# A change to a kernel

A Trainium2 kernel in raw Bass. Each change is traced through the code before it is run; then its result is given, and at the end why.

## The inputs

From the reference program:

~~~python
D_MODEL = 1024
BATCH = 1
SEQ = 256
DEPTH = 2
N_MIXERS = 3
N_ATTN_LAYERS = len(range(0, DEPTH, N_MIXERS))
N_CONV_LAYERS = len(range(1, DEPTH, N_MIXERS))
N_SGU_LAYERS = len(range(2, DEPTH, N_MIXERS))
ATTN_HEADS = 8
ATTN_HEAD_DIM = D_MODEL // (2 * ATTN_HEADS)
Q_BLOCK = 128
REL_BUCKETS = 32
REL_MAX_DIST = 128
CONV_WIDTH = 3
SGU_CHUNK = 128
SGU_GROUPS = 8
SGU_GROUP_DIM = D_MODEL // SGU_GROUPS
PEER_HEADS = 8
PEER_NKEYS = 128
PEER_EXPERTS = PEER_NKEYS * PEER_NKEYS
PEER_KEY_DIM = 256
PEER_HALF = PEER_KEY_DIM // 2
PEER_TOPK = 16
PEER_TOKEN_BLOCK = 128
EPS = 1e-6
kernel_name = "hybrid_diffattn_shortconv_gmlp_peer"
F32 = jnp.float32
_drawn_inputs = setup_inputs
def setup_inputs(seed: int = 0) -> dict:
    key = jax.random.key(seed)
    ks = iter(jax.random.split(key, 32))
    D = D_MODEL
    NA, NC, NS = N_ATTN_LAYERS, N_CONV_LAYERS, N_SGU_LAYERS
    DH = ATTN_HEAD_DIM
    def nrm(shape, scale):
        return jax.random.normal(next(ks), shape, F32) * scale
    return {
        "x": nrm((BATCH, SEQ, D), 1.0),
        "rel_bias": nrm((REL_BUCKETS, ATTN_HEADS), 0.5),
        "norm_mix": 1.0 + nrm((DEPTH, D), 0.02),
        "norm_ffn": 1.0 + nrm((DEPTH, D), 0.02),
        "attn_w_qkv": nrm((NA, D, 3 * D), D ** -0.5),
        "attn_q_gain": 1.0 + nrm((NA, DH), 0.02),
        "attn_k_gain": 1.0 + nrm((NA, DH), 0.02),
        "attn_lam_q1": nrm((NA, DH), 0.1),
        "attn_lam_k1": nrm((NA, DH), 0.1),
        "attn_lam_q2": nrm((NA, DH), 0.1),
        "attn_lam_k2": nrm((NA, DH), 0.1),
        "attn_sub_gain": 1.0 + nrm((NA, 2 * DH), 0.02),
        "attn_w_o": nrm((NA, D, D), D ** -0.5),
        "conv_w_in": nrm((NC, D, 3 * D), D ** -0.5),
        "conv_w": nrm((NC, CONV_WIDTH, D), CONV_WIDTH ** -0.5),
        "conv_w_out": nrm((NC, D, D), D ** -0.5),
        "sgu_w_in": nrm((NS, D, 2 * D), D ** -0.5),
        "sgu_v_gain": 1.0 + nrm((NS, D), 0.02),
        "sgu_w_s": nrm((NS, SGU_GROUPS, SGU_CHUNK, SGU_CHUNK), SGU_CHUNK ** -0.5),
        "sgu_b_s": 1.0 + nrm((NS, SGU_GROUPS, SGU_CHUNK), 0.02),
        "sgu_w_out": nrm((NS, D, D), D ** -0.5),
        "peer_w_q": nrm((DEPTH, D, PEER_HEADS * PEER_KEY_DIM), D ** -0.5),
        "peer_keys": nrm((DEPTH, PEER_HEADS, 2, PEER_NKEYS, PEER_HALF), PEER_HALF ** -0.5),
        "peer_u": nrm((DEPTH, PEER_EXPERTS, D), D ** -0.5),
        "peer_v": nrm((DEPTH, PEER_EXPERTS, D), 0.25),
    }
def setup_inputs(seed=0):
    import zlib
    import numpy as np
    out = dict(_drawn_inputs(seed))
    spreads = {}
    factors = {'attn_lam_q2': 2.799, 'attn_lam_k2': 5.201, 'attn_lam_k1': 2.87}
    for name, (base, spread) in spreads.items():
        noise = np.random.default_rng([zlib.crc32(name.encode()), seed]).standard_normal(out[name].shape)
        drawn = base * np.exp(spread * noise) if base else spread * noise
        out[name] = __import__('jax').numpy.asarray(drawn.astype(out[name].dtype))
    for name, factor in factors.items():
        out[name] = (out[name] * factor).astype(out[name].dtype)
    return out
~~~

## The kernel

This version passes the check below. Parts that the changes do not touch are left out, as marked.

~~~python
import math
from contextlib import ExitStack
import numpy as np
import concourse.bass as bass
from concourse import mybir
F32 = mybir.dt.float32
U32 = mybir.dt.uint32
ALU = mybir.AluOpType
ACT = mybir.ActivationFunctionType
AX = mybir.AxisListType
P = 128
D = 1024
SEQ = 256
DEPTH = 2
# ... lines 15 to 19 left out
PH = 8
TOPK = 16
NKEYS = 128
EXPERTS = NKEYS * NKEYS
SLOTS = PH * TOPK
RING = 8
SPLIT = 2
WINDOWS = DEPTH * (SEQ // P)
ALL = WINDOWS * SLOTS
CHUNK = 512
EPS = 1e-6
LAM_INIT = 0.8 - 0.6 * math.exp(-0.3 * 0)
LOW = -3.0e38
MASKED = -1.0e30
def bucket_of_distance():
    dist = P + np.arange(P)[:, None] - np.arange(SEQ)[None, :]
    n = np.maximum(dist, 0)
    exact = BUCKETS // 2
    nf = np.maximum(n, 1).astype(np.float32)
    large = exact + (np.log(nf / exact) / math.log(MAX_DIST / exact) * (BUCKETS - exact)).astype(np.int32)
    row = np.where(n < exact, n, np.minimum(large, BUCKETS - 1))
    return np.where(dist < 0, BUCKETS, row)
CONSTS = {}
for _name, _size in (("ident", P), ("iota", TOPK), ("gain_mix", DEPTH * KT), ("gain_ffn", DEPTH * KT), ("qk_gain", 2),
                     ("sub_gain", 1), ("taps", 3 * KT), ("lam", 4 * DH)):
    CONSTS[_name] = (sum(size for _, size in CONSTS.values()), _size)
CONST_COLUMNS = sum(size for _, size in CONSTS.values())
def steady_of(n):
    start = (n - 1) * SLOTS
    return {name: start + at for name, at in AT[n].items()}
AT = (
    {},
    dict(q0=12, k0=28, q1=31, k1=58,
         logits0=30, bias0=31, max0=35, exp0=36, diff0=40, turn0=43, values0=47,
         logits1=60, bias1=61, max1=65, exp1=66, diff1=71, turn1=74, values1=78,
         norm0=58, norm1=80, gain=54, y0=62, y1=86, out00=72, out10=83, out01=88, out11=92, h0=92, f0=94, h1=96, f1=98, scale=97,
         wq0=98, wq1=106, wq2=114, wq3=122),
    dict(x=2, in2=6, in4=16, in3=26, in5=36, in0=46, in1=56, z0=25, z1=45, turn_z0=27, turn_z1=47, turn_g0=57, turn_g1=67,
         conv0=38, conv1=50, gain=67, times0=60, times1=69, out00=70, out10=75, out01=79, out11=83, h0=83, f0=85, h1=87, f1=89,
         scale=88, wq0=92, wq1=106, wq2=161, wq3=188),
    dict(x=2, in3=6, in5=15, in2=24, in4=42, in0=51, in1=69, z0=51, z1=25, turn_z0=53, turn_z1=27, turn_g0=62, turn_g1=80,
         conv0=61, conv1=31, gain=80, times0=68, times1=82, out00=77, out10=82, out01=87, out11=91, h0=91, f0=93, h1=95, f1=97,
         scale=96, wq0=98, wq1=108, wq2=132, wq3=156),
)
SECOND_HEAD = 0
FIRST_NORM = 8
LATE_RANK_PROJECT = {1: 0, 2: 34, 3: 59}
QUERY_ORDER = {1: (2, 3, 1, 0)}
RANK_AT = {(0, 3): 75, (1, 2): 133, (1, 3): 149}
HALF = KT // 2
RANK_PIECES = {(0, 1): 1.5, (0, 2): 1.5, (0, 3): 1.25, (1, 0): 2, (2, 0): 1.25, (2, 2): 1.15, (2, 3): 1.15, (3, 0): 1.5}
LATE_IN_PROJECT = {2: 9, 1: 17, 5: 26, 3: 43}
LATE_NORM = {2: 24, 1: 27, 3: 54}
SHARED = {(1, "in", 0), (1, "in", 4), (1, "in", 5), (1, "out", 0), (1, "wq", 0), (1, "wq", 1),
          (3, "in", 1), (3, "in", 2), (3, "in", 3), (3, "in", 5), (3, "out", 0), (3, "out", 1), (3, "wq", 1), (3, "wq", 2), (3, "wq", 3)}
PARTS = 2
DEEP = KT // PARTS
WARM = 3
def chunk_of(n, what, c):
    return QUERY_ORDER[n][c] if what == "wq" and n in QUERY_ORDER else c
def pieces(n, c):
    return RANK_PIECES.get((n, c), 1)
def ranked_at(n, c):
    if (n, c) in RANK_AT:
        return RANK_AT[n, c]
# ... lines 85 to 90 stand in the diff
        self.number = {}
    def begin(self, key):
        self.number[key] = len(self.number)
    def bank(self, key):
        return self.banks[self.number[key] % 2]
    def read_sem(self, key):
        return self.read[self.number[key] % 2]
    def written_sem(self, key):
        return self.written[self.number[key] % 2]
    def times(self, key):
        return self.number[key] // 2
def along(sides, slot):
    for side in sides:
        while side["due"] is not None and side["due"] <= slot:
            side["due"] = next(side["steps"], None)
def begun(*steps):
    return [{"steps": s, "due": 0} for s in steps]
def build(nc, consts, x_rows, x_cols, bias_rows, ffn_rows, w_qkv, w_o, conv_w_in, conv_w_out, peer_w_q, peer_keys, peer_uv, out):
    with ExitStack() as ctx:
        def sb(name, shape, dt=F32):
            return ctx.enter_context(nc.sbuf_tensor(name, shape, dt))
        def psum(name):
            return ctx.enter_context(nc.psum_tensor(name, [P, 512], F32))
        def sem(name):
            return ctx.enter_context(nc.semaphore(name))
        h = sb("h", [P, 2, D])
# ... lines 117 to 127 left out
        ring = sb("ring", [P, RING, 2 * D])
        stream = sb("stream", [P, KT * CHUNK])
        kept = sb("kept", [P, 2, KT * CHUNK])
        work = sb("work", [P, 5 * D])
        rows, scratch, kept_work = work[:, 0:3 * D], work[:, 3 * D:], work[:, D:]
        rows1 = sb("rows1", [P, 2 * D])
        spare = sb("spare", [P, KT * CHUNK])
        vrows = spare[:, 0:2 * D].rearrange("p (b d) -> p b d", b=2)
        bias = spare[:, 2 * D:].rearrange("p (h k) -> p h k", h=HEADS)
        kT = sb("kT", [P, HEADS * SEQ + 16])
        qTa = sb("qTa", [P, HEADS, P])
        yT = qTa
        xTm = [xf[:, b, :].rearrange("p (k t) -> p k t", k=KT) for b in range(2)]
        ex = rows[:, D:3 * D].rearrange("p (i k) -> p i k", i=8)
        attn = scratch[:, 0:D].rearrange("p (i k) -> p i k", i=4)
        aT = scratch[:, D:2 * D].rearrange("p (b i q) -> p b i q", b=2, i=4)
        zT = kT[:, 0:KT * (P + 2)].rearrange("p (c t) -> p c t", c=KT)
        kTh = kT[:, 0:HEADS * SEQ].rearrange("p (b h t) -> p b h t", b=2, h=HEADS)
        qT = sb("qT", [P, 4, P])
        keysT = sb("keysT", [P, 2 * PH, NKEYS])
        score = sb("score", [P, 2, 4, NKEYS])
        pick = sb("pick", [P, 4 * TOPK, TOPK])
        cand = pick[:, 0:2 * TOPK, :].rearrange("p (j a) c -> p j a c", j=2)
        top = sb("top", [P, PH, TOPK])
        top_i = sb("top_i", [P, PH, TOPK], U32)
        top_f = sb("top_f", [P, PH, TOPK])
# ... lines 154 to 159 stand in the diff
        pos_f = sb("pos_f", [P, 2, 2, TOPK])
        row_f = sb("row_f", [P, 2, 2, TOPK])
        idx_f = sb("idx_f", [P, 2, TOPK])
        idx = sb("idx", [P, 2 * SLOTS], U32)
        gates = sb("gates", [P, 2 * SLOTS])
        idx_last = sb("idx_last", [P, 2, SPLIT], U32)
        stat = sb("stat", [P, 8])
        total = sb("total", [P, 1])
        root = sb("root", [P, 8])
        root_t = sb("root_t", [P, 8])
        scale_mix = sb("scale_mix", [P, WINDOWS])
        scale_ffn = sb("scale_ffn", [P, WINDOWS])
        mx = sb("mx", [P, 2, 8])
        sums = sb("sums", [P, 2, 8])
        lam_s = sb("lam_s", [P, 2])
        neg_lam = sb("neg_lam", [P, 1])
        gains = sb("gains", [P, 2])
        dots = sb("dots", [P, RING])
        gelu = sb("gelu", [P, RING])
        weight = sb("weight", [P, RING])
        diag = sb("diag", [P, RING, P])
        acc = [psum("acc0"), psum("acc1")]
        def pool_of(name, banks=None):
            return Pool(banks or [psum(f"{name}0"), psum(f"{name}1")], [sem(f"{name}_written{i}") for i in range(2)],
                        [sem(f"{name}_read{i}") for i in range(2)])
        pp, tt, ss, ff = pool_of("pp"), pool_of("tt"), pool_of("ss"), pool_of("ff", acc)
# ... lines 186 to 194 left out
        slices_in = sem("slices_in")
        w_first_in = [sem(f"w_first_in{i}") for i in range(4)]
        w_second_in = sem("w_second_in")
        warm_ready = sem("warm_ready")
        part_in = [sem(f"part_in{i}") for i in range(PARTS)]
        part_used = sem("part_used")
        v_first_used = sem("v_first_used")
        x_scaled = sem("x_scaled")
        x1_scaled = sem("x1_scaled")
        f_column_copied = sem("f_column_copied")
        mix_scaled = sem("mix_scaled")
        ffn_scaled = sem("ffn_scaled")
        h_ready = sem("h_ready")
        h_finished = sem("h_finished")
        gains_made = sem("gains_made")
        lam_sum = sem("lam_sum")
        lam_exp = sem("lam_exp")
        q_normed = sem("q_normed")
        k_normed = sem("k_normed")
        logit_max = sem("logit_max")
        exps = sem("exps")
        attn_ready = sem("attn_ready")
        y_ready = sem("y_ready")
        yT_ready = sem("yT_ready")
        z_ready = sem("z_ready")
        score_used = sem("score_used")
# ... lines 221 to 226 stand in the diff
        gelu_done = sem("gelu_done")
        weight_ready = sem("weight_ready")
        diag_ready = sem("diag_ready")
        v_used = sem("v_used")
        acc_read = sem("acc_read")
        out_done = sem("out_done")
        dve_step = sem("dve_step")
        out_dram = out.rearrange("a (b p) d -> (a b) p d", p=P)
        uv_dram = peer_uv.rearrange("l e d -> (l e) d")
        half_dram = peer_uv.rearrange("l e (s d) -> (l e s) d", s=2)
        in_dram = [w_qkv[0], conv_w_in[0]]
        out_w_dram = [w_o[0], conv_w_out[0]]
        STREAM = 0
        places = {STREAM: stream[:, :], 6: spare[:, :], 7: kept[:, 0, :], 8: kept[:, 1, :], 9: kept_work, 10: ring[:, 6:8, :].rearrange("p r d -> p (r d)")}
        HOLES, SLICES = 11, 12
        later_keys = kT[:, HEADS * P:HEADS * SEQ]
        holes = [(yT[:, 0:4, :].rearrange("p k t -> p (k t)"), 0, 1), (yT[:, 4:KT, :].rearrange("p k t -> p (k t)"), 1, 1),
                 (later_keys, 2, 2), (rows1[:, CHUNK:4 * CHUNK], 4, 3), (vrows[:, 1, CHUNK:2 * CHUNK], 7, 1)]
        slices = [(rows1[:, CHUNK:4 * CHUNK], 0, 3), (kT[:, KT * (P + 2):KT * (P + 2) + 2 * CHUNK], 3, 2), (rows[:, CHUNK:2 * CHUNK], 5, 1),
                  (kept_slice[:, :], 6, 1), (score[:, 1, :, :].rearrange("p j k -> p (j k)"), 7, 1)]
        scattered = {place: [part[:, i * CHUNK:(i + 1) * CHUNK] for part, _, count in parts for i in range(count)]
                     for place, parts in ((HOLES, holes), (SLICES, slices))}
        for i in range(4):
            places[2 + i] = ring[:, 2 * i:2 * i + 2, :].rearrange("p r d -> p (r d)")
        loads = [(0, "in", 0, 4), (0, "in", 2, 5), (0, "in", 1, STREAM), (0, "in", 3, 3), (0, "in", 4, 2), (0, "in", 5, 7),
                 (0, "out", 0, 8), (0, "out", 1, STREAM), (0, "wq", 0, 5), (1, "in", 2, HOLES), (1, "in", 1, 9), (0, "wq", 1, STREAM)]
# ... lines 253 to 261 left out
        row_of = [FIRST_ROWS[s % RING] if s < SLOTS else LATER_ROWS[(s - SLOTS) % len(LATER_ROWS)] for s in range(ALL)]
# ... lines 263 to 306 left out
        def _(pe):
# ... lines 308 to 330 left out
            def project_part(pool, n, what, c, src, ks, columns=slice(0, CHUNK), part=""):
                width = columns.stop - columns.start
                key = (n, what + part, c)
# ... lines 334 to 390 left out
            def turn_queries(n, c, part="", js=range(2)):
                copied(pe, pp, (n, "wq" + part, c))
                transpose4((n, "qt" + part, c), tiles(query_rows(n, c), 2 * js[0], 2 * len(js)))
            def score_keys(n, c, part="", js=range(2)):
                pe.wait_ge(keys_in, 16 * (n // 2 + 1))
                copied(pe, tt, (n, "qt" + part, c))
                key = (n, "score" + part, c)
# ... lines 398 to 477 left out
            def rank(n, c, at):
                if n and c == 0:
                    for half in range(2):
                        yield at + HALF * half
                        copied(pe, tt, (n, "f", half))
                        yield from project(pp, n, "wq", c, xT, at + HALF * half, range(HALF * half, HALF * (half + 1)))
# ... lines 484 to 511 left out
            def output(n):
                at = steady_of(n)
                for half in range(2):
                    for c in range(2):
                        yield at[f"out{c}{half}"]
                        if c == 0 and n == 1:
                            copied(pe, tt, (1, "y", half))
                        elif c == 0:
                            pe.wait_ge(yT_ready, 2 * (n - 2) + half + 1)
                        yield from project(pp, n, "out", c, yT, at[f"out{c}{half}"], range(HALF * half, HALF * (half + 1)))
# ... lines 522 to 528 left out
            def gated_input(n):
# ... lines 530 to 533 left out
                for i, c in enumerate(in_order(n)):
                    for half in range(2):
                        yield at[f"in{c}"] + HALF * half
                        if i == 0:
                            copied(pe, tt, (n, "x", half))
                        yield from project(pp, n, "in", c, xTm[n % 2], at[f"in{c}"] + HALF * half, range(HALF * half, HALF * (half + 1)))
# ... lines 540 to 549 left out
            def add_expert(s):
                n, k = divmod(s, SLOTS)
# ... lines 552 to 557 left out
                for half in range(2):
                    if n and k == 0:
                        pe.wait_ge(acc_read, 2 * (n - 1) + half + 1)
                    mm = nc.tensor.matmul(acc[half][:, :], diag[:, s % RING, :], row[:, D + half * 512:D + (half + 1) * 512],
                                          start=(k == 0), stop=(k == SLOTS - 1))
                    if s == ALL - 1 and half == 0:
# ... lines 564 to 566 left out
            sides = begun(late(1), late_input(2), turn_late("q", 0), late_input(1), turn_late("k", 0), attention(0), late_input(5),
                          turn_late("q", 1), late(2), late_input(3), turn_late("k", 1), late(3), turn_mixed(0), attention(1), turn_mixed(1),
                          output(1), turn_output(1), *(experts(1, c) for c in range(4)))
            for n in (2, 3):
                sides += begun(gated_input(n), turn_gated(n), output(n), turn_output(n), *(experts(n, c) for c in range(4)))
            for s in range(ALL):
                if s > 1:
                    add_expert(s - 2)
                along(sides, s)
# ... lines 576 to 578 left out
        def _(sp):
# ... lines 580 to 597 left out
            def load_stream(n, what, c, before, previous):
                size = DEEP * CHUNK
                for part in range(PARTS):
                    if previous is not None and part < PARTS - 1:
                        sp.wait_ge(part_used, (PARTS - 1) * (before - 1) + part + 1)
                    elif previous is not None:
                        written(sp, pp, last_reader(*previous))
                    sp.dma_start(stream[:, part * size:(part + 1) * size],
                                 matrix_of(n, what, c)[:, part * size:(part + 1) * size]).then_inc(part_in[part], 16)
            def load_holes(parts, columns):
                for part, k, count in parts:
                    sp.dma_start(part, columns[:, k * CHUNK:(k + count) * CHUNK]).then_inc(holes_in, 16)
            def load_slices(columns):
                sp.wait_ge(score_used, 8)
                written(sp, tt, (1, "qt", 3))
                for part, k, count in slices:
                    sp.dma_start(part, columns[:, k * CHUNK:(k + count) * CHUNK]).then_inc(slices_in, 16)
# ... lines 615 to 619 left out
                elif place == HOLES:
                    load_holes(holes[2:], matrix_of(n, what, c))
                elif place == SLICES:
                    load_slices(matrix_of(n, what, c))
                elif (n, what, c) not in ((0, "in", 0), (0, "in", 2)):
                    if place == 9:
                        sp.wait_ge(y_ready, 2 if n == 1 else 4)
                    elif place in previous:
                        written(sp, pp, last_reader(*previous[place]))
                    elif place == 6:
                        sp.wait_ge(logit_max, 4)
                        written(sp, values_pool(1), (1, "values", 1))
                    elif place == 10:
                        sp.wait_ge(v_used, max(s for s in range(ALL) if row_of[s] in (6, 7)) + 1)
                    sp.dma_start(places[place], matrix_of(n, what, c)).then_inc(w_in[place], 16)
                if (n, what, c) == (0, "wq", 1):
                    written(sp, pp, (0, "out", 1))
                    load_holes(holes[0:2], matrix_of(1, "in", 2))
                previous[place] = n, what, c
            for b in range(2):
                for c in range(2 - b):
                    sp.wait_ge(h_finished, 2 * (2 + b) + c + 1)
                    sp.dma_start(out_dram[b][:, c * CHUNK:(c + 1) * CHUNK], h[:, b, c * CHUNK:(c + 1) * CHUNK]).then_inc(out_done, 16)
            sp.wait_ge(out_done, 64)
        @block.gpsimd
        def _(pool):
# ... lines 646 to 651 stand in the diff
                    if s < 2:
                        pool.wait_ge(idx_ready, s + 1)
                    elif s == TOPK // 2:
                        pool.wait_ge(idx_ready, 3)
                    elif k % TOPK == 0:
                        pool.wait_ge(idx_ready, s // TOPK + 3)
                    if s < RING:
                        if ring_at(s) < 2:
                            written(pool, ff, (1, "in", 4))
                        elif ring_at(s) < 4:
                            written(pool, pp, (0, "in", 3))
                        elif ring_at(s) < 6:
                            written(pool, ff, (1, "in", 0))
                        else:
                            written(pool, pp, (0, "wqb", 0))
                    else:
                        pool.wait_ge(v_used, row_before[s] + 1)
                    dst, landed, _ = slot(s)
                    at = s % (2 * SLOTS)
                    if s < ALL - SPLIT:
                        nc.gpsimd.indirect_dma_start(dst, None, uv_dram, bass.IndirectOffsetOnAxis(idx[:, at:at + 1], 0)).then_inc(landed, 16)
# ... lines 673 to 678 stand in the diff
                nc.gpsimd.indirect_dma_start(dst[:, D:], None, half_dram, bass.IndirectOffsetOnAxis(idx_last[:, 1, last:last + 1], 0)).then_inc(v_last_in[s - ALL], 16)
        @block.scalar
        def _(act):
            def copy(pool, key, dst, scale=1.0):
                written(act, pool, key)
                width = 1
                for size in dst.shape[1:]:
                    width *= size
                src = pool.bank(key)[:, 0:width]
                if len(dst.shape) == 3:
                    src = src.rearrange("p (a c) -> p a c", a=dst.shape[1])
                nc.scalar.activation(dst, src, ACT.Copy, scale=scale).then_inc(pool.read_sem(key), 1)
            def copy_scaled(key, dst, columns):
                written(act, tt, key)
                for j in range(4):
                    ins = nc.scalar.activation(dst[:, j, :], tt.bank(key)[:, j * P:(j + 1) * P], ACT.Copy, scale=columns[:, j:j + 1])
                    if j < 3 and key[0:2] == (0, "f"):
                        ins.then_inc(f_column_copied, 1)
                ins.then_inc(tt.read_sem(key), 1)
            def copy_in(pool, n, c):
                if n < 2:
                    dst = mixed_rows(n, c) if c < 4 else vrows[:, n, (c - 4) * CHUNK:(c - 3) * CHUNK]
                else:
                    dst = rows[:, 0:CHUNK]
                act.wait_ge(mix_scaled, n + 1)
                copy(pool, (n, "in", c), dst, scale_mix[:, n:n + 1])
# ... lines 705 to 727 left out
            def copy_queries(n, c, part="", js=range(2)):
                act.wait_ge(ffn_scaled, n + 1)
                dst = query_rows(n, c)[:, 256 * js[0]:256 * js[0] + 256 * len(js)]
                copy(pp, (n, "wq" + part, c), dst, scale_ffn[:, n:n + 1])
            def copy_turned(n, c, part="", js=range(2)):
                copy(tt, (n, "qt" + part, c), qT[:, 2 * js[0]:2 * js[0] + 2 * len(js), :])
            def copy_scores(n, c, part="", js=range(2)):
# ... lines 735 to 738 left out
                key = (n, "score" + part, c)
# ... lines 740 to 743 left out
            def exponential_gates(n, c, js=range(2)):
                act.wait_ge(best_ready, PH * n + 2 * c + js[-1] + 1)
                nc.scalar.activation(best_e[:, js[0]:js[-1] + 1, :], best_e[:, js[0]:js[-1] + 1, :], ACT.Exp).then_inc(best_exp, len(js))
            def front():
# ... lines 748 to 766 left out
                exponentials(0, 0, 0, 8)
                copy_qk(0, "k", 1)
                copy_in(pp, 0, 4)
                copy_attention(0, 0, 0)
                copy_values(0, 0)
                exponentials(0, 1, 0, 8)
                copy_y(0, 0)
                copy_in(pp, 0, 5)
                copy_attention(0, 1, 0)
                copy_values(0, 1)
                copy_y(0, 1)
                written(act, pp, (0, "in", 5))
                copy_f(0, 0)
                copy_f(0, 1)
                copy_queries(0, 0, "a", range(0, 1))
                copy_turned(0, 0, "a", range(0, 1))
                copy_scores(0, 0, "a", range(0, 1))
                copy_queries(0, 0, "b", range(1, 2))
                copy_turned(0, 0, "b", range(1, 2))
                copy_in(ff, 1, 0)
                copy_scores(0, 0, "b", range(1, 2))
                exponential_gates(0, 0, range(0, 1))
                copy_in(ff, 1, 4)
            def rank(n, c, at):
                yield at + 8
                copy_queries(n, c)
                yield at + 10
# ... lines 794 to 801 stand in the diff
            def late(c):
                yield from rank(0, c, LATE_RANK_PROJECT[c])
            def late_input(c):
                yield LATE_IN_PROJECT[c] + 8
                copy_in(pp, 1, c)
            def turn_late(what, c):
                yield steady_of(1)[f"{what}{c}"] + 1
                copy_qk(1, what, c)
            def attention(c):
                at = steady_of(1)
                for half in range(2):
                    yield at[f"exp{c}"] + 2 * half
                    exponentials(1, c, 4 * half, 4)
                for kb in range(2):
                    yield at[f"turn{c}"] + kb + 1
                    copy_attention(1, c, kb)
                yield at[f"values{c}"] + 1
                copy_values(1, c)
            def turn_mixed(c):
                yield steady_of(1)[f"y{c}"] + 1
                copy_y(1, c)
            def output(n):
                at = steady_of(n)
                for c in range(2):
                    yield at[f"f{c}"] + 1
                    copy_f(n, c)
# ... lines 828 to 835 left out
            def new_keys():
                yield steady_of(1)["wq3"] + 14
# ... lines 838 to 841 left out
            def gated_input(n):
                at = steady_of(n)
                for c in range(2):
                    yield at["x"] + c + 1
                    if c == 0:
                        act.wait_ge(dot_done, SLOTS * (n - 1))
# ... lines 848 to 863 left out
            def weigh(s):
                r = s % RING
                at = s % (2 * SLOTS)
# ... lines 867 to 869 left out
                nc.scalar.activation(weight[:, r:r + 1], gelu[:, r:r + 1], ACT.Copy, scale=gates[:, at:at + 1]).then_inc(weight_ready, 1)
                act.wait_ge(weight_ready, s + 1)
                if s >= RING:
                    act.wait_ge(v_used, s - RING + 1)
                nc.scalar.activation(diag[:, r, :], ident, ACT.Copy, scale=weight[:, r:r + 1]).then_inc(diag_ready, 1)
            front()
            sides = begun(second_head(), late(1), late_input(2), turn_late("q", 0), late_input(1), turn_late("k", 0), attention(0),
                          late_input(5), turn_late("q", 1), late(2), late_input(3), turn_late("k", 1), new_gain(1), late(3), turn_mixed(0),
                          attention(1), turn_mixed(1), output(1), *(experts(1, c) for c in range(4)), new_keys())
            for n in (2, 3):
                sides += begun(gated_input(n), turn_gated(n), new_gain(n), output(n), *(experts(n, c) for c in range(4)))
            for s in range(ALL):
                weigh(s)
                along(sides, s)
# ... lines 884 to 886 left out
        def _(dve):
# ... lines 888 to 1041 left out
            def ranked(n, c, part="", js=range(2)):
                copied(dve, ss, (n, "score" + part, c))
                j0, j1 = js[0], js[-1] + 1
                first, last = 4 * (c % 2) + 2 * j0, 4 * (c % 2) + 2 * j1
                yield from top16([score_of(n, c)[:, j, :] for j in range(2 * j0, 2 * j1)], [top[:, k, :] for k in range(first, last)],
                                 [top_i[:, k, :] for k in range(first, last)])
                if j1 == 2:
# ... lines 1049 to 1052 left out
                shape = [P, j1 - j0, TOPK, TOPK]
                link(nc.vector.tensor_tensor(cand[:, j0:j1, :, :], halves[:, :, 0, :].unsqueeze(3).to_broadcast(shape),
# ... lines 1055 to 1059 left out
                link(nc.vector.tensor_scalar(pos2[:, j0:j1, 0, :], pos[:, j0:j1, :], 4, None, ALU.logical_shift_right))
                link(nc.vector.tensor_scalar(pos2[:, j0:j1, 1, :], pos[:, j0:j1, :], TOPK - 1, None, ALU.bitwise_and))
                link(nc.vector.tensor_copy(pos_f[:, j0:j1, :, :], pos2[:, j0:j1, :, :]))
                yield
                picked = pos_f[:, j0:j1, :, :].rearrange("p j s k -> p (j s k)")
                hot = pick[:, 2 * TOPK * j0:2 * TOPK * j1, :]
                shape = [P, 2 * TOPK * (j1 - j0), TOPK]
                link(nc.vector.tensor_tensor(hot, picked.unsqueeze(2).to_broadcast(shape), iota.unsqueeze(1).to_broadcast(shape), ALU.is_equal))
                yield
                by_half = hot.rearrange("p (h k) a -> p h k a", k=TOPK)
                link(nc.vector.tensor_tensor(by_half, by_half, top_f[:, first:last, :].unsqueeze(2).to_broadcast([P, 2 * (j1 - j0), TOPK, TOPK]),
                                             ALU.mult))
                yield
                link(nc.vector.tensor_reduce(row_f[:, j0:j1, :, :].rearrange("p j s k -> p (j s k)"), hot, AX.X, ALU.add))
                yield
                link(nc.vector.scalar_tensor_tensor(out=idx_f[:, j0:j1, :], in0=row_f[:, j0:j1, 0, :], scalar=float(NKEYS), in1=row_f[:, j0:j1, 1, :],
                                                    op0=ALU.mult, op1=ALU.add))
                at = n % 2 * SLOTS + (2 * c + j0) * TOPK
                size = (j1 - j0) * TOPK
                link(nc.vector.tensor_scalar(idx[:, at:at + size], idx_f[:, j0:j1, :].rearrange("p j k -> p (j k)"),
                                             float(n // 2 * EXPERTS), None, ALU.add))
                if (n, c) == (WINDOWS - 1, 3):
                    for half in range(2):
                        link(nc.vector.tensor_scalar(idx_last[:, half, :], idx_f[:, 1, TOPK - SPLIT:TOPK], 2.0, float(2 * (n // 2) * EXPERTS + half),
                                                     ALU.mult, ALU.add))
                dve.sem_inc(idx_ready, j1 - j0)
                pair = best[:, 2 * c + j0:2 * c + j1, :]
                link(nc.vector.tensor_tensor(best_e[:, j0:j1, :], pair, pair[:, :, 0:1].to_broadcast([P, j1 - j0, TOPK]), ALU.subtract))
                dve.sem_inc(best_ready, j1 - j0)
            def first_head():
                half = TOPK // 2
                copied(dve, ss, (0, "scorea", 0))
                rows2 = [score[:, 0, j, :] for j in range(2)]
                whole(top8(rows2, [top[:, k, 0:half] for k in range(2)], [top_i[:, k, 0:half] for k in range(2)]))
                link(nc.vector.tensor_copy(top_f[:, 0:2, 0:half], top_i[:, 0:2, 0:half]))
# ... lines 1095 to 1099 left out
                shape = [P, half, half]
                link(nc.vector.tensor_tensor(few.rearrange("p (a c) -> p a c", c=half), top[:, 0, 0:half].unsqueeze(2).to_broadcast(shape),
                                             top[:, 1, 0:half].unsqueeze(1).to_broadcast(shape), ALU.add))
                whole(top8([few], [best[:, 0, 0:half]], [pos[:, 0, 0:half]]))
                first_indices(0, half, 3)
                for j in range(2):
                    ins = nc.vector.match_replace(rows2[j], top[:, j, 0:half], rows2[j], LOW)
                link(ins)
                whole(top8(rows2, [top[:, k, half:TOPK] for k in range(2)], [top_i[:, k, half:TOPK] for k in range(2)]))
                link(nc.vector.tensor_copy(top_f[:, 0:2, half:TOPK], top_i[:, 0:2, half:TOPK]))
                shape = [P, TOPK, TOPK]
                link(nc.vector.tensor_tensor(cand[:, 0, :, :], top[:, 0, :].unsqueeze(2).to_broadcast(shape),
                                             top[:, 1, :].unsqueeze(1).to_broadcast(shape), ALU.add))
                flat = cand[:, 0, :, :].rearrange("p a c -> p (a c)")
                link(nc.vector.match_replace(flat, best[:, 0, 0:half], flat, LOW))
                whole(top8([flat], [best[:, 0, half:TOPK]], [pos[:, 0, half:TOPK]]))
                first_indices(half, TOPK, 4)
                link(nc.vector.tensor_tensor(best_e[:, 0, :], best[:, 0, :], best[:, 0, 0:1].to_broadcast([P, TOPK]), ALU.subtract))
                dve.sem_inc(best_ready, 1)
            def first_indices(first, last, bits):
                span = 1 << bits
                count = last - first
                where = pos[:, 0, first:last]
                link(nc.vector.tensor_scalar(pos2[:, 0, 0, 0:count], where, bits, None, ALU.logical_shift_right))
                link(nc.vector.tensor_scalar(pos2[:, 0, 1, 0:count], where, span - 1, None, ALU.bitwise_and))
                link(nc.vector.tensor_copy(pos_f[:, 0, :, 0:count], pos2[:, 0, :, 0:count]))
                shape = [P, 2, count, span]
                hot = pick[:, 32:48, 0:span].rearrange("p (h k) a -> p h k a", h=2)
                link(nc.vector.tensor_tensor(hot, pos_f[:, 0, :, 0:count].unsqueeze(3).to_broadcast(shape),
                                             iota[:, 0:span].unsqueeze(1).unsqueeze(1).to_broadcast(shape), ALU.is_equal))
                link(nc.vector.tensor_tensor(hot, hot, top_f[:, 0:2, 0:span].unsqueeze(2).to_broadcast(shape), ALU.mult))
                link(nc.vector.tensor_reduce(row_f[:, 0, :, 0:count], hot, AX.X, ALU.add))
                link(nc.vector.scalar_tensor_tensor(out=idx_f[:, 0, 0:count], in0=row_f[:, 0, 0, 0:count], scalar=float(NKEYS),
                                                    in1=row_f[:, 0, 1, 0:count], op0=ALU.mult, op1=ALU.add))
                later = max(first, 1)
                link(nc.vector.tensor_copy(idx[:, later:last], idx_f[:, 0, later - first:count]))
                dve.sem_inc(idx_ready, 1)
            def gate_values(n, c, js=range(2)):
                j0, j1 = js[0], js[-1] + 1
# ... lines 1139 to 1144 stand in the diff
                link(nc.vector.tensor_tensor(g3, best_e[:, j0:j1, :], best_s[:, j0:j1].unsqueeze(2).to_broadcast([P, j1 - j0, TOPK]), ALU.mult))
            def paced(steps, at, per_slot):
                for i, _ in enumerate(steps):
                    if int((i + 1) / per_slot) > int(i / per_slot):
                        yield at + int((i + 1) / per_slot)
            def front():
                link(nc.vector.memset(diag[:, 0:4, :], 0.0))
                dve.sem_inc(warm_ready, 1)
                dve.wait_ge(const_in, 16)
                dve.wait_ge(x_first_in, 16)
                scale_columns(xT, 0, 4)
                dve.wait_ge(x_cols_in[0], 16)
                scale_columns(xT, 4, KT)
                prepare_gains()
                dve.wait_ge(x_in[0], 16)
                whole(scale_for_mixer(0))
                whole(norm_qk(pp, 0, 0))
                prepare_lambda()
                whole(norm_qk(pp, 0, 2))
                whole(norm_qk(pp, 0, 1))
                dve.wait_ge(bias_in, 16)
                for bank_no in range(4):
                    add_bias(0, bank_no)
                negative_max(0, 0)
                whole(norm_qk(pp, 0, 3))
                whole(difference(0, 0))
                for bank_no in range(4, 8):
                    add_bias(0, bank_no)
                negative_max(0, 1)
                whole(norm_values(0, 0))
                whole(difference(0, 1))
                whole(norm_values(0, 1))
                dve.wait_ge(x_in[1], 16)
                whole(scale_for_mixer(1))
                add_output(0, 0)
                add_output(0, 1)
                whole(scale_for_experts(0))
                expert_rows(0)
                first_head()
                gate_values(0, 0, range(0, 1))
            def first_norm():
                yield FIRST_NORM
                yield from paced(norm_qk(ff, 1, 0), FIRST_NORM, 1)
            def second_head():
                yield SECOND_HEAD
                yield from paced(ranked(0, 0, "b", range(1, 2)), SECOND_HEAD, 3)
                yield SECOND_HEAD + 7
                gate_values(0, 0, range(1, 2))
            def late(c):
# ... lines 1194 to 1200 stand in the diff
                yield at
                yield from paced(norm_qk(pp, 1, c), at, 1)
            def attention(c):
                at = steady_of(1)
                for i in range(4):
                    yield at[f"bias{c}"] + i
                    add_bias(1, 4 * c + i)
                yield at[f"max{c}"]
                negative_max(1, c)
                yield at[f"diff{c}"]
                yield from paced(difference(1, c), at[f"diff{c}"], 1)
                yield at[f"norm{c}"]
                yield from paced(norm_values(1, c), at[f"norm{c}"], 1)
            def output(n):
                at = steady_of(n)
                for c in range(2):
                    yield at[f"h{c}"]
                    add_output(n, c)
                yield at["scale"]
                yield from paced(scale_for_experts(n), at["scale"], 1)
                yield at["scale"] + 3
                expert_rows(n)
            def experts(n, c):
# ... lines 1224 to 1230 stand in the diff
                yield at["x"] + 4
                yield from paced(scale_for_mixer(n), at["x"] + 4, 1)
                yield at["x"] + 7
                if n == 2:
                    link(nc.vector.memset(zT[:, :, 0:2], 0.0))
                else:
                    link(nc.vector.tensor_copy(zT[:, :, 0:2], zT[:, :, P:P + 2]))
                for c in gated_order(n):
                    yield at[f"z{c}"]
                    copied(dve, pp, (n, "in", 2 + c))
                    key = (n, "in", 4 + c)
                    written(dve, pp, key)
                    part = rows[:, 0:CHUNK]
                    link(nc.vector.scalar_tensor_tensor(out=part, in0=pp.bank(key)[:, :], scalar=scale_mix[:, n:n + 1], in1=part,
                                                        op0=ALU.mult, op1=ALU.mult))
                    dve.sem_inc(pp.read_sem(key), 1)
                    dve.sem_inc(z_ready, 1)
            def convolve(n):
                at = steady_of(n)
                for c in gated_order(n):
                    for w in range(3):
                        yield at[f"conv{c}"] + w
                        if w == 0:
                            copied(dve, tt, (n, "z", c))
                        for k in range(4 * c, 4 * c + 4):
                            z = zT[:, k, w:w + P]
# ... lines 1257 to 1262 left out
                for c in range(2):
# ... lines 1264 to 1266 left out
                    part = yT[:, 4 * c:4 * c + 4, :]
                    link(nc.vector.tensor_tensor(part, part, tt.bank(key)[:, :].rearrange("p (k t) -> p k t", t=P), ALU.mult))
                    dve.sem_inc(tt.read_sem(key), 1)
                    dve.sem_inc(yT_ready, 1)
            def finish(n):
                b = n % 2
                yield SLOTS * (n + 1)
                if n == WINDOWS - 1:
                    dve.wait_ge(v_first_used, 1)
                else:
                    dve.wait_ge(v_used, SLOTS * (n + 1))
                for c in range(2):
                    if n == WINDOWS - 1 and c == 1:
# ... lines 1280 to 1284 left out
            def dot(s):
                row, landed, count = slot(s)
                dve.wait_ge(landed, count)
                nc.vector.tensor_tensor_reduce(row[:, 0:D], row[:, 0:D], xf[:, s // SLOTS % 2, :], 1.0, 0.0, ALU.mult, ALU.add,
                                               dots[:, s % RING:s % RING + 1]).then_inc(dot_done, 1)
            front()
            sides = begun(*(finish(n) for n in range(WINDOWS - 1)))
            sides += begun(second_head(), first_norm(), late_input(2), late(1), late_input(1), attention(0), late(2), late_input(3), late(3), attention(1),
                           output(1), *(experts(1, c) for c in range(4)))
            for n in (2, 3):
                sides += begun(gated_input(n), convolve(n), output(n), *(experts(n, c) for c in range(4)))
            for s in range(ALL):
                dot(s)
                along(sides, s)
# ... lines 1299 to 1305 left out
def laid_out(inputs):
# ... lines 1307 to 1309 left out
    parts = dict(ident=np.eye(P, dtype=np.float32), iota=np.tile(np.arange(TOPK, dtype=np.float32), (P, 1)),
# ... lines 1311 to 1314 left out
    return dict(
# ... lines 1316 to 1320 left out
        peer_keys=inputs["peer_keys"].reshape(DEPTH, 2 * PH, NKEYS, P).transpose(0, 3, 1, 2).reshape(DEPTH, P, 2 * PH * NKEYS),
# ... lines 1322 to 1335 left out
~~~

## The check

Each version is built for the chip and then run in the instruction-level simulator with its race detector on. The run must end, and the outputs must be finite and agree with the reference within bounds. A version can fail by a data race, a semaphore race, a deadlock, NaN or inf, wrong values, a read of memory that it has not written, or a refusal by the build. The simulator fills memory that was never written with NaN and refuses most reads of bytes that still belong to an earlier tile.

## Change 1, to the kernel above

~~~diff
--- before.py
+++ after.py
@@ -85,6 +85,11 @@
     return 13 + (steady_of(n)[f"wq{c}"] if n else LATE_RANK_PROJECT[c])
 def gates_from(n, c):
     return int(15 / pieces(n, c)) + 1
+def powers_at(n, c):
+    at = ranked_at(n, c) + gates_from(n, c)
+    return at + (RING - 1 if at < SLOTS else 5)
+def gates_at(n, c):
+    return ranked_at(n, c) + gates_from(n, c) + 4
 class Pool:
     def __init__(self, banks, written, read):
         self.banks, self.written, self.read = banks, written, read
@@ -154,6 +159,7 @@
         kept_slice = sb("kept_slice", [P, CHUNK])
         best = sb("best", [P, PH, TOPK])
         best_e = sb("best_e", [P, 2, TOPK])
+        euler = sb("euler", [P, TOPK])
         best_s = sb("best_s", [P, 2])
         pos = sb("pos", [P, 2, TOPK], U32)
         pos2 = sb("pos2", [P, 2, 2, TOPK], U32)
@@ -221,6 +227,7 @@
         idx_ready = sem("idx_ready")
         best_ready = sem("best_ready")
         best_exp = sem("best_exp")
+        euler_set = sem("euler_set")
         uv_in = [sem(f"uv_in{i}") for i in range(RING)]
         v_last_in = [sem(f"v_last_in{i}") for i in range(SPLIT)]
         dot_done = sem("dot_done")
@@ -646,6 +653,14 @@
             pool.wait_ge(const_in, 16)
             pool.wait_ge(x_cols_in[1], 16)
             nc.gpsimd.tensor_tensor(xT1, xT1, gain_mix[:, 0:KT].unsqueeze(2).to_broadcast([P, KT, P]), ALU.mult).then_inc(x1_scaled, 1)
+            nc.gpsimd.memset(euler[:, :], math.e).then_inc(euler_set, 1)
+            pool.wait_ge(euler_set, 1)
+            def powers(n, c):
+                for j in range(2):
+                    yield powers_at(n, c) + j
+                    pool.wait_ge(best_ready, PH * n + 2 * c + 2)
+                    nc.gpsimd.tensor_tensor(best_e[:, j, :], euler[:, :], best_e[:, j, :], ALU.pow).then_inc(best_exp, 1)
+            sides = begun(*(powers(n, c) for n in range(WINDOWS) for c in range(4) if n or c))
             for n in range(WINDOWS):
                 for k in range(SLOTS):
                     s = n * SLOTS + k
@@ -673,6 +688,7 @@
                     else:
                         last = s - ALL + SPLIT
                         nc.gpsimd.indirect_dma_start(dst[:, 0:D], None, half_dram, bass.IndirectOffsetOnAxis(idx_last[:, 0, last:last + 1], 0)).then_inc(landed, 16)
+                    along(sides, s)
             for s in range(ALL - SPLIT, ALL):
                 dst, _, _ = slot(s)
                 last = s - ALL + SPLIT
@@ -794,8 +810,6 @@
                 copy_turned(n, c)
                 yield at + 12
                 copy_scores(n, c)
-                yield ranked_at(n, c) + gates_from(n, c)
-                exponential_gates(n, c)
             def second_head():
                 yield SECOND_HEAD + 6
                 exponential_gates(0, 0, range(1, 2))
@@ -1139,6 +1153,8 @@
                 at = n % 2 * SLOTS + (2 * c + j0) * TOPK
                 size = (j1 - j0) * TOPK
                 dve.wait_ge(best_exp, PH * n + 2 * c + j1)
+                if n >= 2:
+                    dve.wait_ge(weight_ready, (n - 2) * SLOTS + (2 * c + j1) * TOPK)
                 link(nc.vector.tensor_reduce(best_s[:, j0:j1], best_e[:, j0:j1, :], AX.X, ALU.add))
                 link(nc.vector.reciprocal(best_s[:, j0:j1], best_s[:, j0:j1]))
                 g3 = gates[:, at:at + size].rearrange("p (h k) -> p h k", k=TOPK)
@@ -1194,7 +1210,7 @@
                 at = ranked_at(0, c)
                 yield at
                 yield from paced(ranked(0, c), at, pieces(0, c))
-                yield at + gates_from(0, c) + 1
+                yield gates_at(0, c)
                 gate_values(0, c)
             def late_input(c):
                 at = LATE_NORM[c]
@@ -1224,7 +1240,7 @@
                 at = ranked_at(n, c)
                 yield at
                 yield from paced(ranked(n, c), at, pieces(n, c))
-                yield at + gates_from(n, c) + 1
+                yield gates_at(n, c)
                 gate_values(n, c)
             def gated_input(n):
                 at = steady_of(n)
~~~

### Trace

1. Hunks in order.
   - New `powers_at` and `gates_at`: pacing slots for the exponentials and the gate writes.
   - New SBUF `euler` [P,16] F32, 64 bytes per partition.
   - New semaphore `euler_set`.
   - Pool gets a memset of `euler`, a wait, `powers` side generators (wait `best_ready`, write `best_e[:, j, :]`, increment `best_exp`), and `along(sides, s)` after each gather.
   - Act `rank` loses `exponential_gates(n, c)`.
   - `gate_values` gets a `weight_ready` wait for n >= 2.
   - Both DVE callers move the gate step from `at + gates_from + 1` to `gates_at`, that is `at + gates_from + 4`.

2. Operands of the new Pool instruction: `tensor_tensor(best_e[:, j, :], euler[:, :], best_e[:, j, :], ALU.pow)`. All are [P,16] F32 in SBUF, with no PSUM operand. `euler` is written by the memset, and Pool waits `euler_set` >= 1 before any read. Each Q7 core keeps to its own 16 partitions. The Trainium skill does not list `pow` for this engine, so a small build risk stays. The values are e raised to (score - max), base positive and exponent <= 0, so they are finite and in [0,1].

3. Does Pool read `best_e` after DVE wrote it? `ranked` writes it through `link(...)`, then does `dve.sem_inc(best_ready, j1 - j0)`. `link` belongs to a hidden part; the former Act reader relied on the same pair. The count for (0,1) is 0+2+2 = 4: one from `first_head`, one from (0,0,"b"), two from (0,1). For (3,3) it is 24+6+2 = 32. The counts agree.

4. `best_exp` now has two incrementing engines. Act gives 1 in `front` and 1 in `second_head`; Pool gives the rest. Can a Pool increment meet the wait for 2? Pool's first needs `best_ready` >= 4, issued by DVE at the end of `ranked(0,1)`, which starts at slot 13. DVE passes its wait for 2 at slot 7. Thus the wait for 2 can only be met by Act. Afterwards only Pool increments, one per j, and (0,1) waits for 4. No semaphore race.

5. Pacing table, A = `ranked_at + gates_from`, with gates at A+4:
   - (0,1): 13+11 = 24, gates 28, powers 31 and 32.
   - (0,2): 47+11 = 58, gates 62, powers 65 and 66.
   - (0,3): 75+13 = 88, gates 92, powers 95 and 96.
   - (1,0): 111+8 = 119, gates 123, powers 126 and 127.
   - (1,1): 119+16 = 135, gates 139.
   - (1,2): 149, gates 153.
   - (1,3): 165, gates 169.
   - (2,0): 233+13 = 246, gates 250.
   - (2,1): 247+16 = 263, gates 267.
   - (2,2): 13+128+161 = 302, `int(15/1.15)+1` = 14, A = 316, gates 320, powers 321 and 322.
   - (2,3): 329+14 = 343, gates 347.
   - (3,0): 367+11 = 378, gates 382, powers 383 and 384.
   - (3,1): 393, gates 397. (3,2): 417, gates 421. (3,3): 441, gates 445.

6. Can DVE at A+4 wait on Pool for ever? For A < 128, the second power follows gather A+8. With eight ring rows that gather needs `v_used` >= A+1, so expert A must be summed, which PE does in its trip A+2. This needs `dot(A)` and `weigh(A)`, both before DVE's trip A+4. For later windows the offset 5 fits six rows: gather A+6 needs expert A again. `LATER_ROWS` is left out; place 10 waits out the last use of rows 6 and 7, which agrees with six. No cycle shows.

7. Can a gather on the way need indices not yet made? Gather 64 waits `idx_ready` 7, gather 320 waits 23, gather 384 waits 27. Each is supplied by the same chunk's `ranked`, whose index increment precedes its `best_ready` increment. Gathers 32 and 96 behave likewise. Closed.

8. `best_e` reuse: (2,0) gates at 250, while the next write by `ranked(2,1)` comes near 262. (1,0) gates at 123 and the next write near 134; (3,0) 382 against 392. Every gate step has waited for its powers before DVE rewrites the buffer. Closed.

9. Overwriting `gates` for n >= 2: the old order came through Act's exponential. Its replacement is `dve.wait_ge(weight_ready, (n - 2) * SLOTS + (2 * c + j1) * TOPK)`. For (2,2) that is 96, covering window 0 columns 64 to 95. The reads of the old window are ordered.

10. The other direction: what tells Act that new gates are in place? `weigh(s)` reads `scale=gates[:, at:at + 1]`. `gate_values` ends in a `link(...)` with no dedicated increment. The semaphore list from `slices_in` to `dve_step` has no gate-ready name (lines 186 to 194 are left out). Act's lines 867 to 869 are also left out; they must at least produce `gelu` from `dots`, for which `dot_done` is the printed semaphore. The visible ordering is therefore `dot_done` reaching s+1: DVE's gate write in an earlier trip precedes `dot(s)`. This requires the gate slot to be strictly below the first slot that uses it.

11. Test of that requirement. First uses: (0,1) 32, (0,2) 64, (0,3) 96, (1,0) 128, (2,0) 256, (2,1) 288, (2,2) 256+64 = 320, (2,3) 352, (3,0) 384. Gate slots 28, 62, 92, 123, 250, 267, 347 and 382 are all below. For (2,2) the gate slot is 320, equal to the first use. Before the change it was 317.

12. Follow slot 320. DVE runs `dot(320)`, which brings `dot_done` to 321, and only then `along(sides, 320)` enters `gate_values(2, 2)`. It writes `gates` from `at` = 0+4*16 = 64, columns 64 to 95. Act's `weigh(320)` reads column 320 % 256 = 64 after the dot and gelu. Meanwhile DVE is held for `best_exp` 22, which Pool gives after gathers 321 and 322. Act can read window 0's old gate, and nothing printed orders the read with the new write. The old guard does not help: the `weight_ready` wait is for 96, already met. The removed Act exponential, at its slot 316, held Act only for `best_ready`, and gave no wait on the write either; 317 was safe only because `dot(318)` onward follows it.

13. Does something on Act before `weigh(320)` wait for this write? Act's sides through 319 depend on DVE steps before the gate step, since DVE issues it only after `dot(320)`. Only a gate wait inside lines 867 to 869 could close it, and no named semaphore serves that purpose.

14. Weighing. The Pool arithmetic, the shared count and the ring progress hold as far as printed. The fault that follows is the gate step for (2,2) landing on the very slot whose weight reads column 64: DVE write against Act read with no order. The race detector would meet it before any comparison of values. The forecast is a data race on `gates`, with uncertainty from the hidden lines of `weigh`.

Verdict before the run: it fails with a data race (chance of passing: 23 in 100).

### Result

The version failed with a data race.

~~~text
RaceCondition: Single-core race (core 0)
WRITE(gates) without proper synchronization with prior op READ(gates) which is Activation instruction #1128, but this WRITE is only synchronized with Activation instructions through #1117.
Prior Instruction I-7485 : ACT Activation wait:S[gelu_done]>=321 out=[dt.float32@weight_set:[[8, 128], [1, 1]]] in=[dt.float32@gelu_set:[[8, 128], [1, 1]], 0, dt.float32@gates_set+64:[[256, 128], [1, 1]], 0] func=ActivationFunctionType.Copy  update:S[weight_ready]++1
Current Instruction I-11180 : DVE TensorTensor wait:S[dve_step]>=583 out=[dt.float32@gates_set+64:[[256, 128], [1, 32]]] in=[dt.float32@best_e_set:[[32, 128], [1, 32]], dt.float32@best_s_set:[[2, 128], [1, 2], [0, 16]]] op=AluOpType.mult  update:S[dve_step]++1
~~~

## Trying a fix

Steps 11 and 12 found it: `WRITE(gates)` at `gates_set+64`, DVE I-11180, is issued at slot 320 after `dot(320)`, while ACT I-7485, behind `gelu_done` 321, is `weigh(320)` reading that column. The (2,2) gate slot must be at most 319; every other chunk's already precedes its first use.

~~~diff
--- before.py
+++ after.py
@@ -68,5 +68,5 @@
 RANK_AT = {(0, 3): 75, (1, 2): 133, (1, 3): 149}
 HALF = KT // 2
-RANK_PIECES = {(0, 1): 1.5, (0, 2): 1.5, (0, 3): 1.25, (1, 0): 2, (2, 0): 1.25, (2, 2): 1.15, (2, 3): 1.15, (3, 0): 1.5}
+RANK_PIECES = {(0, 1): 1.5, (0, 2): 1.5, (0, 3): 1.25, (1, 0): 2, (2, 0): 1.25, (2, 2): 1.25, (2, 3): 1.15, (3, 0): 1.5}
 LATE_IN_PROJECT = {2: 9, 1: 17, 5: 26, 3: 43}
 LATE_NORM = {2: 24, 1: 27, 3: 54}
~~~

With 1.25, `gates_from(2, 2)` is 13, so A is 315, the gates are written at 319 before `dot(320)`, and the powers follow gathers 320 and 321. Gather 321 likely needs expert 315, which PE adds in trip 317, so DVE at 319 is not in a cycle. `ranked(2, 2)` still starts at 302. The risks are a left-out user of the pace and a later fault, such as the build's view of `pow` or its accuracy. Chance of passing: 85 in 100.

The patched version passed the check.

The run confirms that with pieces of 1.25 for (2, 2) the check finds no race on `gates`; the patched version was not run on a chip. The patch cures the fault and keeps the whole change, only pacing `ranked(2, 2)` more tightly on DVE. By the printed numbers, `+ 3` in `gates_at` would also give 319, untried. That gather 321 needs expert 315 rests on the left-out `LATER_ROWS`, as the forecast's "likely" says.

## Why change 1 failed

The rule comes from the code: DVE runs `dot(s)` before `along(sides, s)`, and no printed line of Act waits for `dve_step`, which the gate write itself raises; what orders the write before the weight's read is the increment of a later dot. So the gate slot must lie strictly below the chunk's first expert. Before the change the +1 gave 317 for (2, 2), three slots clear.

A chip would be harmed. The write also waits for powers that Pool issues after gathers 321 and 322, so Act would likely scale by window 0's old gate. The architecture page of the Trainium skill says engines are ordered only by semaphores.

The trace in hindsight. The forecast before the run was right, by the true cause. Steps 11 and 12 decided it, and they hold. The slots of step 5 and the guard value of step 9 recount correctly. Steps 10 and 13 rested on left-out lines of `weigh`; the message settles that nothing there orders this read with the write. Step 2's doubt whether the build takes `ALU.pow` on Pool is settled, since the program was built and simulated, and the patched version's values agree with the reference. Step 6 rested on an inference of six rows for `LATER_ROWS`; the patched version ends, which shows no deadlock but does not prove the count.

To carry over. When a paced producer step is moved later and its consumer is ordered only by another per-slot increment on the same engine, recompute the step's slot for every chunk. Where the increment comes before the side steps in a trip, as here, the slot must lie strictly below the first consuming slot; where it comes after them, the same slot is enough.
